# A change to a kernel

A Trainium2 kernel in Tile for eight cores. Each change is traced through the code before it is run; then its result is given, and at the end why.

## The inputs

From the reference program:

~~~python
D_MODEL = 2048
BATCH = 1
SEQ = 256
DEPTH = 2
CHUNK = 64
N_META = 16
D_FF = 4 * D_MODEL
MIX_WIDTH = D_MODEL
POOL_WIDTH = MIX_WIDTH // 2
POOL_WINDOWS = (2, 4, 8, 16)
POOL_GROUP = POOL_WIDTH // len(POOL_WINDOWS)
SSM_WIDTH = MIX_WIDTH - POOL_WIDTH
SSM_GROUP_CH = 16
SSM_GROUPS = SSM_WIDTH // SSM_GROUP_CH
SSM_STATE = 64
DT_MIN = 0.001
DT_MAX = 0.1
HEAD_DIM = 128
N_HEADS = D_MODEL // HEAD_DIM
N_KV_HEADS = 4
KV_GROUP = N_HEADS // N_KV_HEADS
IDX_HEADS = 16
IDX_DIM = 64
ROPE_THETA = 500000.0
ROPE_FRAC = 4
TOPK_MAX = 256
Q_BLOCK = 128
EPS = 1e-6
N_EVEN = (DEPTH + 1) // 2
N_ODD = DEPTH // 2
Q_W = N_HEADS * HEAD_DIM
KV_W = N_KV_HEADS * HEAD_DIM
IQ_W = IDX_HEADS * IDX_DIM
C_IN_WIDTH = Q_W + 2 * KV_W + IQ_W + IDX_DIM + IDX_HEADS
kernel_name = 'hybrid_pool_s5_dsa_block'
_drawn_inputs = setup_float32
def setup_float32(seed: int = 0) -> dict:
    key = jax.random.key(0)
    ks = jax.random.split(key, 24)
    f32 = jnp.float32
    def nrm(k, shape, s):
        return jax.random.normal(k, shape, f32) * s
    n_idx = jnp.arange(SSM_STATE, dtype=f32)
    return {
        'x': nrm(ks[0], (BATCH, SEQ, D_MODEL), 1.0),
        'meta': nrm(ks[1], (N_META, D_MODEL), 1.0),
        'norm_g': 1.0 + nrm(ks[2], (DEPTH, 4, D_MODEL), 0.02),
        'ab_w_in': nrm(ks[3], (N_EVEN, D_MODEL, MIX_WIDTH), D_MODEL ** -0.5),
        'pool_w': nrm(ks[4], (N_EVEN, len(POOL_WINDOWS), POOL_GROUP, POOL_GROUP), POOL_GROUP ** -0.5),
        'pool_scale': 1.0 + nrm(ks[5], (N_EVEN, POOL_WIDTH), 0.02),
        's5_lambda_re': -0.5 + nrm(ks[6], (N_EVEN, SSM_GROUPS, SSM_STATE), 0.01),
        's5_lambda_im': math.pi * n_idx + nrm(ks[7], (N_EVEN, SSM_GROUPS, SSM_STATE), 0.01),
        's5_log_dt': jax.random.uniform(ks[8], (N_EVEN, SSM_GROUPS), f32, math.log(DT_MIN), math.log(DT_MAX)),
        's5_b_re': nrm(ks[9], (N_EVEN, SSM_GROUPS, SSM_STATE, SSM_GROUP_CH), (2.0 * SSM_GROUP_CH) ** -0.5),
        's5_b_im': nrm(ks[10], (N_EVEN, SSM_GROUPS, SSM_STATE, SSM_GROUP_CH), (2.0 * SSM_GROUP_CH) ** -0.5),
        's5_c_re': nrm(ks[11], (N_EVEN, SSM_GROUPS, SSM_GROUP_CH, SSM_STATE), (2.0 * SSM_STATE) ** -0.5),
        's5_c_im': nrm(ks[12], (N_EVEN, SSM_GROUPS, SSM_GROUP_CH, SSM_STATE), (2.0 * SSM_STATE) ** -0.5),
        's5_d': nrm(ks[13], (N_EVEN, SSM_GROUPS, SSM_GROUP_CH), 1.0),
        's5_w_glu': nrm(ks[14], (N_EVEN, SSM_WIDTH, SSM_WIDTH), SSM_WIDTH ** -0.5),
        'ab_w_out': nrm(ks[15], (N_EVEN, MIX_WIDTH, D_MODEL), MIX_WIDTH ** -0.5),
        'c_w_in': nrm(ks[16], (N_ODD, D_MODEL, C_IN_WIDTH), D_MODEL ** -0.5),
        'c_w_out': nrm(ks[17], (N_ODD, Q_W, D_MODEL), Q_W ** -0.5),
        'mlp_w1': nrm(ks[18], (DEPTH, D_MODEL, D_FF), D_MODEL ** -0.5),
        'mlp_w2': nrm(ks[19], (DEPTH, D_FF, D_MODEL), D_FF ** -0.5),
    }
def setup_float32(seed=0):
    import zlib
    import numpy as np
    out = dict(_drawn_inputs(seed))
    spreads = {}
    factors = {}
    for name, (base, spread) in spreads.items():
        noise = np.random.default_rng([zlib.crc32(name.encode()), seed]).standard_normal(out[name].shape)
        drawn = base * np.exp(spread * noise) if base else spread * noise
        out[name] = __import__('jax').numpy.asarray(drawn.astype(out[name].dtype))
    for name, factor in factors.items():
        out[name] = (out[name] * factor).astype(out[name].dtype)
    return out
def setup_inputs():
    return {k: jnp.asarray(v).astype(jnp.bfloat16) for k, v in setup_float32(0).items()}
~~~

## The kernel

This version passes the check below. Parts that the changes do not touch are left out, as marked.

~~~python
import math
import numpy as np
import ml_dtypes
from concourse import mybir
import concourse.bass as bass
AF = mybir.ActivationFunctionType
OP = mybir.AluOpType
AX = mybir.AxisListType
bf = mybir.dt.bfloat16
hf = mybir.dt.float16
f32 = mybir.dt.float32
ALL = ("core_a", "core_b", "hbm")
G8 = [list(range(8))]
NB = ml_dtypes.bfloat16
T, TX, NM, KT = 272, 256, 16, 16
EPS = 1e-6
NC = 68
L = 4
def input_shard_spec():
    return {
        "x": (None, ALL, None),
        "meta": (ALL, None),
# ... lines 23 to 37 left out
def exch_pos():
    pos = []
    for h in range(2):
        for r in range(8):
            pos.append(2 * r + h)
            pos += [16 + 32 * r + 16 * h + j for j in range(16)]
    return np.array(pos)
def constants():
# ... lines 46 to 57 left out
    for d in (128, 64):
# ... lines 59 to 66 left out
        tabs += [np.tile(c, (128 // d, 1)), np.tile(s, (128 // d, 1))]
    cb = np.concatenate([ident, p128, p64], axis=1).astype(NB)
    ct = np.concatenate(tabs, axis=1).astype(np.float16)
    idx = np.concatenate([np.arange(L + 1), L * np.arange(NC)]).astype(np.float32)
    cf = np.tile(idx[None, :], (128, 1)).astype(np.float32)
    pg = np.zeros((4, 128, 3, T), np.float32)
# ... lines 73 to 96 left out
def kernel(tc, ins, outs):
    from contextlib import ExitStack
    with ExitStack() as st:
        _kernel(tc, ins, outs, st)
def _kernel(tc, ins, outs, st):
    nc = tc.nc
    V, S, P, PE, SP = nc.vector, nc.scalar, nc.gpsimd, nc.tensor, nc.sync
    st.enter_context(tc.manual_schedule())
    pool = st.enter_context(tc.sbuf_pool(name="sb", bufs=1))
    wk = st.enter_context(tc.sbuf_pool(name="wk", bufs=2))
# ... lines 107 to 109 left out
    def ps(dt=f32):
        cnt[0] += 1
        return pp.tile([128, 512 if dt == f32 else 1024], dt, name=f"ps{cnt[0]}", tag="ps")
    early = tc.sbuf_pool(name="early", bufs=1)
    cur = [early.__enter__()]
    def sb(shape, dt, name, tag=None):
        return cur[0].tile(shape, dt, name=name, tag=tag or name)
    def keep(shape, dt, name):
        return pool.tile(shape, dt, name=name)
    def mm(out, l, r, start, stop, **k):
        PE.matmul(out, l, r, start=start, stop=stop, **k)
    fz = pool.tile([128, 512], hf, name="fz")
    fbank = fp.tile([128, 512], f32, name="fbank")
    def fill(n):
        for _ in range(n):
            PE.matmul(fbank[:], fz[:, 0:128], fz[:], start=True, stop=True)
    tog = [0]
    def evac(out, in_):
        tog[0] += 1
        if tog[0] % 2:
            V.tensor_copy(out, in_)
        else:
            S.copy(out, in_)
    cb_n, ct_n, cf_n, pg_n, al_n, sl_n = constants()
    cb_d = nc.inline_tensor(cb_n, name="k_cb")
# ... lines 135 to 146 left out
    wp = w2t[:, 5:7, :].rearrange("p a b -> p (a b)").rearrange("p (k c) -> p k c", k=KT)
    wg = w2t[:, 7, 0:1024].rearrange("p (k c) -> p k c", k=8)
    pw = w2t[:, 7, 1024:1280].rearrange("p (k c) -> p k c", k=2)
    cf = sb([128, L + 1 + NC], f32, "cf")
    ngraw = keep([128, 128], bf, "ngraw")
    lamraw = sb([8, 128], bf, "lamraw")
# ... lines 153 to 155 left out
    S.dma_start(out=xown[0:32, :], in_=ins["x"][0])
    S.dma_start(out=xown[32:34, :], in_=ins["meta"][:, :])
    S.dma_start(out=cb[:, 0:128], in_=cb_d[:, 0:128])
    ldv = ins["s5_log_dt"].rearrange("o (j e) -> o e j", e=2)
    for e in range(2):
        P.dma_start(out=ldt[64 * e : 64 * e + 64, :], in_=ldv[:, e, :].to_broadcast([64, 4]))
    P.dma_start(out=cf[:], in_=cf_d[:, :])
    for ri, b in enumerate(("s5_b_re", "s5_b_im")):
        P.dma_start(out=braw[:, ri, :, :], in_=ins[b][0].rearrange("(j e) n c -> (e n) j c", e=2))
    SP.dma_start(out=lamraw[0:4, :], in_=ins["s5_lambda_re"].rearrange("o (j e) n -> (o j) (e n)", e=2))
    SP.dma_start(out=lamraw[4:8, :], in_=ins["s5_lambda_im"].rearrange("o (j e) n -> (o j) (e n)", e=2))
    SP.dma_start(out=ngraw[:], in_=ins["norm_g"].rearrange("l i (k p) -> (l i k) p", p=128))
    wiv = ins["ab_w_in"][0].rearrange("(k p) c -> p k c", p=128)
    for ks in (slice(0, 8), slice(8, 16)):
        SP.dma_start(out=ws[:, ks, :], in_=wiv[:, ks, bass.ds(pid * 128 + 1024, 128)])
        if ks.start == 0:
            for ri, c in enumerate(("s5_c_re", "s5_c_im")):
                SP.dma_start(out=craw[:, ri, 0, :], in_=ins[c][0].rearrange("g c n -> (g c) n"))
    dcol = sb([128, 1], bf, "dcol")
    SP.dma_start(out=dcol[:], in_=ins["s5_d"].rearrange("o g c -> (g c) o"))
# ... lines 176 to 181 left out
    def gate(ap):
        i = ngate[0]
        ngate[0] += 1
        w = 2 if ap.dtype == f32 else 1
        o = gate_t[0:1, 2 * i : 2 * i + w]
        SP.dma_start(out=o.bitcast(ap.dtype) if ap.dtype != hf else o, in_=ap)
    loads = []
    def pump(ap, n=1):
        if loads:
            gate(ap)
        for _ in range(n):
            if loads:
                loads.pop(0)()
    def add(out, in_):
        loads.append(lambda: SP.dma_start(out=out, in_=in_))
    def load_w1(l):
        v = ins["mlp_w1"][l].rearrange("(k p) c -> p k c", p=128)
        for q in range(8):
            add(w1t[:, 2 * q : 2 * q + 2, :], v[:, 2 * q : 2 * q + 2, :])
    def load_w2(l):
        v = ins["mlp_w2"][l].rearrange("(k p) c -> p k c", p=128)
        for q in range(8):
            add(w2t[:, q, :], v[:, q, :])
    ident = cb[:, 0:128]
    p128 = cb[:, 128:256]
# ... lines 207 to 209 left out
    )
    ybuf = keep([128, 8, T], hf, "ybuf")
    rsb2 = keep([128, 2, 8, KT * 17], hf, "rsb2")
    rsb = [rsb2[:, h] for h in range(2)]
# ... lines 214 to 221 left out
    obuf = [obuf2[:, 2048 * h : 2048 * h + 2048].rearrange("p (r f) -> p r f", r=8) for h in range(2)]
    shared = [t[:] for t in [ybuf, rsb2, scb, mbuf, agb2, rbuf2]]
    cc = st.enter_context(tc.collective(replica_groups=G8, shared_outs=shared, sems=44))
    sem = iter(cc.sems)
    def a2a(out, in_, pat="R p S f -> S p R f", later=None):
        s = next(sem)
        inc = cc.remote_dma_broadcast_einops(out, in_, remote_sem=s, rearrange=pat)
        if later is None:
            cc.wait_inc(s, inc, acquire=[out])
        else:
            later.append((s, inc, out))
    def gather(out, in_, pat="R p f -> S p R f"):
        s = next(sem)
        inc = cc.remote_dma_broadcast_einops(out, in_, remote_sem=s, repeat=pat)
        cc.wait_inc(s, inc, acquire=[out])
    V.memset(fz[:], 0.0)
    epsc = keep([128, 1], f32, "epsc")
    V.memset(epsc[:], EPS)
    warm = keep([1, 4], f32, "warm")
    S.activation(warm[:, 3:4], epsc[0:1, :], AF.Exp)
    dt = sb([128, 4], f32, "dt")
    S.activation(dt[:], ldt[:], AF.Exp)
# ... lines 244 to 261 left out
    PE.transpose(gps[:, 0:128], ngraw[:], ident)
    fill(7)
    lam = sb([128, 2, 4], f32, "lam")
    V.tensor_copy(lam[:].rearrange("p a b -> p (a b)"), lps[:, 0:8])
    dl = sb([128, 2, 4], f32, "dl")
    V.tensor_tensor(dl[:], lam[:], dt[:].unsqueeze(1).to_broadcast([128, 2, 4]), op=OP.mult)
    marg = sb([128, 4, L + 1], f32, "marg")
    V.tensor_tensor(
        marg[:],
        dl[:, 0, :].unsqueeze(2).to_broadcast([128, 4, L + 1]),
        cf[:, 0 : L + 1].unsqueeze(1).to_broadcast([128, 4, L + 1]),
        op=OP.mult,
    )
# ... lines 275 to 278 left out
    MAGIC = 1.5 * 2**23
    def turns(eng, lo, n, tag):
        a_ = sb([128, 2, 4, n], f32, f"ang{tag}")
        eng.tensor_tensor(
            a_[:, 1],
            dlp[:].unsqueeze(2).to_broadcast([128, 4, n]),
            cf[:, lo : lo + n].unsqueeze(1).to_broadcast([128, 4, n]),
            op=OP.mult,
        )
        eng.tensor_scalar(a_[:, 0], a_[:, 1], 0.25, None, op0=OP.add)
        yield a_
        r_ = sb([128, 2, 4, n], f32, f"rnd{tag}")
        eng.tensor_scalar(r_[:], a_[:], MAGIC, MAGIC, op0=OP.add, op1=OP.subtract)
        eng.tensor_tensor(a_[:], a_[:], r_[:], op=OP.subtract)
        yield a_
    small = turns(V, 0, L + 1, "s")
    next(small)
    ang = next(small)
    trig = sb([128, 2, 4, L + 1], f32, "trig")
    S.activation(trig[:], ang[:], AF.Sin, scale=6.283185)
    gT = keep([128, 2, 4, KT], f32, "gT")
    V.tensor_copy(gT[:].rearrange("p a b c -> p (a b c)"), gps[:, 0:128])
    big = turns(P, L + 1, NC, "b")
    next(big)
    xv = ops_[:, 0:544].rearrange("p (k i) -> p k i", i=34)
    xx = xv[:, :, 0:32].rearrange("p k (h j) -> p h k j", h=2)
    xm = xv[:, :, 32:34].rearrange("p k h -> p h k")
    xs = sb([128, 2, KT, 17], hf, "xs")
    g0 = gT[:, 0, 0, :].unsqueeze(1)
    V.tensor_tensor(xs[:, :, :, 0], xm, g0.to_broadcast([128, 2, KT]), op=OP.mult)
    for h in range(2):
        V.tensor_tensor(
            xs[:, h, :, 1:17], xx[:, h], g0[:, 0].unsqueeze(2).to_broadcast([128, KT, 16]), op=OP.mult
        )
        gather(agb[h], xs[:, h].rearrange("p k j -> p (k j)"))
    sqx = sb([128, 2, KT, 17], bf, "sqx")
    S.activation(sqx[:, :, :, 1:17], xx, AF.Square)
    S.activation(sqx[:, :, :, 0], xm, AF.Square)
    S.copy(craw[:, :, 1, :], craw[:, :, 0, :])
    angb = next(big)
    xms = ps()
    for k in range(KT):
        mm(xms[:, 0:34], mean1[:], sqx[:, :, k, :], k == 0, k == KT - 1)
    xr = sb([128, 2, 17], f32, "xr")
    S.activation(xr[:].rearrange("p h j -> p (h j)"), xms[:, 0:34], AF.Sqrt, bias=epsc[:])
    cps = ps(bf)
    for ri in range(2):
        PE.transpose(cps[:, ri * 128 : ri * 128 + 128], craw[:, ri].rearrange("p d n -> p (d n)"), ident)
    tcnt = [0]
    def tt(a, b, op, shape=(128, 4), eng=None, dt_=f32):
        tcnt[0] += 1
        o = sb(list(shape), dt_, f"tt{tcnt[0]}")
        (eng or V).tensor_tensor(o[:], a, b, op=op)
        return o
    sq2 = tt(lam[:], lam[:], OP.mult, (128, 2, 4))
    den = tt(sq2[:, 0], sq2[:, 1], OP.add)
    V.reciprocal(den[:], den[:])
    lamd = tt(lam[:], den[:].unsqueeze(1).to_broadcast([128, 2, 4]), OP.mult, (128, 2, 4))
    pw2 = sb([128, 2, 4, L + 1], f32, "pw2")
    V.tensor_tensor(pw2[:], mag[:].unsqueeze(1).to_broadcast([128, 2, 4, L + 1]), trig[:], op=OP.mult)
    pw_re, pw_im = pw2[:, 0], pw2[:, 1]
    z2 = sb([128, 2, 4], f32, "z2")
    V.tensor_scalar(z2[:, 0], pw2[:, 0, :, 1], 1.0, None, op0=OP.subtract)
    V.tensor_copy(z2[:, 1], pw2[:, 1, :, 1])
    fa = tt(z2[:], lamd[:, 0].unsqueeze(1).to_broadcast([128, 2, 4]), OP.mult, (128, 2, 4))
    fb = tt(z2[:], lamd[:, 1].unsqueeze(1).to_broadcast([128, 2, 4]), OP.mult, (128, 2, 4))
    fre = tt(fa[:, 0], fb[:, 1], OP.add)
    fim = tt(fa[:, 1], fb[:, 0], OP.subtract)
    B4 = (128, 2, 4, 16)
    bx = tt(braw[:], fre[:].unsqueeze(1).unsqueeze(3).to_broadcast(list(B4)), OP.mult, B4)
    by = tt(braw[:], fim[:].unsqueeze(1).unsqueeze(3).to_broadcast(list(B4)), OP.mult, B4)
    bre = tt(bx[:, 0], by[:, 1], OP.subtract, (128, 4, 16))
    bim = tt(bx[:, 1], by[:, 0], OP.add, (128, 4, 16))
    V.reciprocal(xr[:], xr[:])
    gather(rbuf2[:].rearrange("p r h j -> p r (h j)"), xr[:].rearrange("p h j -> p (h j)"))
    def powers(t, n):
        return t[:, :, 0:n].rearrange("p j k -> p k j").unsqueeze(3).to_broadcast([128, n, 4, 16])
    def over_k(t, n):
        return t.unsqueeze(1).to_broadcast([128, n, 4, 16])
    gate(xr[0:1, 0, 0:1])
    SP.dma_start(out=wp, in_=wiv[:, :, bass.ds((pid // 2) * 256, 256)])
    SP.dma_start(out=cb[:, 128:], in_=cb_d[:, 128:])
    SP.dma_start(out=ctb[:], in_=ct_d[:, :])
    SP.dma_start(out=pgt[:].rearrange("p a b -> p (a b)"), in_=pg_d[bass.ds((pid // 2) * 128, 128), :])
    SP.dma_start(out=pw, in_=ins["pool_w"][0, 0].rearrange("(k p) c -> p k c", p=128))
    SP.dma_start(out=wg, in_=ins["s5_w_glu"][0].rearrange("(k p) c -> p k c", p=128))
    for i in range(2):
        SP.dma_start(out=wo[:, i, :], in_=ins["ab_w_out"][0][bass.ds(pid * 128 + 1024 * i, 128), :])
    load_w1(0)
    load_w2(0)
    for _ in range(1):
        loads.pop(0)()
    dec = sb([128, 2, 4, NC], f32, "dec")
    for i in range(2):
        P.tensor_copy(dec[:, i], mag[:, :, L : L + 1].to_broadcast([128, 4, NC]))
    P.memset(dec[:, :, :, 0], 0.0)
    cn = sb([128, 2, 4, 16], f32, "cn")
    cpv = cps[:, 0:256].rearrange("p (i j e c) -> p i j e c", i=2, j=4, e=2)
    for e in range(2):
        r = slice(64 * e, 64 * e + 64)
        S.copy(cn[r, 0], cpv[r, 0, :, e, :])
        S.mul(cn[r, 1], cpv[r, 1, :, e, :], -1.0)
    trigb = sb([128, 2, 4, NC], f32, "trigb")
    S.activation(trigb[:], angb[:], AF.Sin, scale=6.283185)
    hres = keep([128, 2, KT, 17], f32, "hres")
    S.copy(hres[:, :, :, 1:17], xx)
    S.copy(hres[:, :, :, 0], xm)
    cs16 = sb([128, 2, 4, NC], hf, "cs16")
    S.copy(cs16[:], trigb[:])
    C4 = (128, L + 1, 4, 16)
    q1 = tt(powers(pw_re, L + 1), over_k(cn[:, 0], L + 1), OP.mult, C4, P)
    q2 = tt(powers(pw_im, L + 1), over_k(cn[:, 1], L + 1), OP.mult, C4, P)
    q3 = tt(powers(pw_re, L + 1), over_k(cn[:, 1], L + 1), OP.mult, C4, P)
    q4 = tt(powers(pw_im, L + 1), over_k(cn[:, 0], L + 1), OP.mult, C4, P)
    for e in range(2):
        r = slice(64 * e, 64 * e + 64)
        P.tensor_tensor(caexp[r, 0, :, :, e, :], q1[r], q2[r], op=OP.add)
        P.tensor_tensor(caexp[r, 1, :, :, e, :], q3[r], q4[r], op=OP.subtract)
    W4 = (128, L, 4, 16)
    m1 = tt(powers(pw_re, L), over_k(bre[:], L), OP.mult, W4)
    m2 = tt(powers(pw_im, L), over_k(bim[:], L), OP.mult, W4)
    m3 = tt(powers(pw_re, L), over_k(bim[:], L), OP.mult, W4)
    m4 = tt(powers(pw_im, L), over_k(bre[:], L), OP.mult, W4)
    for e in range(2):
        r = slice(64 * e, 64 * e + 64)
        V.tensor_tensor(wexp[r, 0, :, :, e, :], m1[r], m2[r], op=OP.subtract)
        V.tensor_tensor(wexp[r, 1, :, :, e, :], m3[r], m4[r], op=OP.add)
    av = [agb[h].rearrange("p r (k j) -> p r k j", k=KT) for h in range(2)]
    fill(2)
    ups = ps()
    for h in range(2):
        for k in range(KT):
            mm(ups[:, 136 * h : 136 * h + 136], ws[:, k, :], av[h][:, :, k, :], k == 0, k == KT - 1)
    wl = sb([128, 2, L, 128], hf, "wl")
    wps = [ps(hf), ps(hf)]
    for ri in range(2):
        for k in range(L):
            o = k * 128
            PE.transpose(wps[ri][:, o : o + 128], wexp[:, ri, k].rearrange("p j e c -> p (j e c)"), identh[:])
    us = sb([128, NC, L], hf, "us")
    usf = us[:].rearrange("p c s -> p (c s)")
    def to_natural(dst, h):
        m_ = dst[:, 0:16].rearrange("p (r h) -> p h r", h=2)[:, h]
        x_ = dst[:, 16:T].rearrange("p (r h j) -> p h r j", r=8, h=2)[:, h]
        return m_, x_
    for h in range(2):
        m_, x_ = to_natural(usf, h)
        uv = ups[:, 136 * h : 136 * h + 136].rearrange("p (r j) -> p r j", r=8)
        V.tensor_tensor(m_, uv[:, :, 0], rbuf[h][:, :, 0], op=OP.mult)
        V.tensor_tensor(x_, uv[:, :, 1:17], rbuf[h][:, :, 1:17], op=OP.mult)
    V.tensor_copy(wl[:, 0].rearrange("p k m -> p (k m)"), wps[0][:, 0:512])
    S.copy(wl[:, 1].rearrange("p k m -> p (k m)"), wps[1][:, 0:512])
    S.activation(warm[:, 0:1], epsc[0:1, :], AF.Gelu_apprx_tanh)
    dcf = sb([128, 1], f32, "dcf")
    V.tensor_copy(dcf[:], dcol[:])
    dd = sb([128, 128], hf, "dd")
    V.tensor_scalar(dd[:], ident, dcf[:, 0:1], None, op0=OP.mult)
    pscf = sb([128, 1], f32, "pscf")
    V.tensor_copy(pscf[:], pscol[:])
    gsc = sb([128, 2, 4, NC], hf, "gsc")
    cosr, sinr = trigb[:, 0], trigb[:, 1]
    sps = []
    for j in range(4):
        s_ = ps()
        sps.append(s_)
        for ri in range(2):
            for s in range(L):
                mm(
                    s_[:, ri * NC : (ri + 1) * NC],
                    wl[32 * j : 32 * j + 32, ri, L - 1 - s, :],
                    us[32 * j : 32 * j + 32, :, s],
                    s == 0,
                    s == L - 1,
                    tile_position=(32 * j, 0),
                )
    upT = sb([128, 2, 2, 136], hf, "upT")
    ups2 = []
    def pool_in(c):
        tp = ps()
        ups2.append(tp)
        for h in range(2):
            for k in range(KT):
                mm(tp[:, 136 * h : 136 * h + 136], wp[:, k, c * 128 : c * 128 + 128], av[h][:, :, k, :], k == 0, k == KT - 1)
    pool_in(0)
    kps = ps()
    for j in range(4):
        for ri in range(2):
            mm(
                kps[32 * j : 32 * j + 32, 0 : L * 32],
                wexp[:, ri, 0, j].rearrange("p e c -> p (e c)"),
                caexp[:, ri, 0:L, j].rearrange("p k e c -> p k (e c)"),
                ri == 0,
                ri == 1,
                tile_position=(0, 32 * j),
            )
    for j in range(4):
        r = slice(32 * j, 32 * j + 32)
        S.copy(kl[r, :, 32 * j : 32 * j + 32], kps[r, 0 : L * 32].rearrange("p (k m) -> p k m", k=L))
    wrot = sb([128, 2, 4, NC], f32, "wrot")
    for j in range(4):
        v = sps[j][:, 0 : 2 * NC].rearrange("p (i c) -> p i c", i=2)
        t1 = wk.tile([128, 2, NC], f32, name="t1")
        t2 = wk.tile([128, 2, NC], f32, name="t2")
        V.tensor_tensor(t1[:], v, cosr[:, j, :].unsqueeze(1).to_broadcast([128, 2, NC]), op=OP.mult)
        V.tensor_tensor(t2[:], v, sinr[:, j, :].unsqueeze(1).to_broadcast([128, 2, NC]), op=OP.mult)
        V.tensor_tensor(wrot[:, 0, j, :], t1[:, 0, :], t2[:, 1, :], op=OP.add)
        V.tensor_tensor(wrot[:, 1, j, :], t1[:, 1, :], t2[:, 0, :], op=OP.subtract)
    V.tensor_tensor_scan(
        gsc[:].rearrange("p i j c -> p (i j c)"),
        dec[:].rearrange("p i j c -> p (i j c)"),
        wrot[:].rearrange("p i j c -> p (i j c)"),
        0.0,
        op0=OP.mult,
        op1=OP.add,
    )
    hst = sb([128, 2, 4, NC], hf, "hst")
    u1 = sb([128, 2, 4, NC], hf, "u1")
    u2 = sb([128, 2, 4, NC], hf, "u2")
    V.tensor_tensor(u1[:], gsc[:], cs16[:, 0].unsqueeze(1).to_broadcast([128, 2, 4, NC]), op=OP.mult)
    V.tensor_tensor(u2[:], gsc[:], cs16[:, 1].unsqueeze(1).to_broadcast([128, 2, 4, NC]), op=OP.mult)
    V.tensor_tensor(hst[:, 0], u1[:, 0], u2[:, 1], op=OP.subtract)
    V.tensor_tensor(hst[:, 1], u1[:, 1], u2[:, 0], op=OP.add)
    yps = ps()
    yv = yps[:, 0:T].rearrange("p (c s) -> p c s", s=L)
    mm(yv, dd[:], us[:], True, False, skip_group_check=True)
    for lag in range(L):
        mm(yv[:, :, lag:L], kl[:, lag, :], us[:, :, 0 : L - lag], False, False, skip_group_check=True)
    for s in range(L):
        for j in range(4):
            for ri in range(2):
                mm(
                    yv[32 * j : 32 * j + 32, 1:NC, s],
                    caexp[:, ri, s + 1, j].rearrange("p e c -> p (e c)"),
                    hst[:, ri, j, 0 : NC - 1],
                    False,
                    s == L - 1 and ri == 1,
                    tile_position=(0, 32 * j),
                    skip_group_check=True,
                )
    ysend = sb([128, 2, 8, 17], hf, "ysend")
    for h in range(2):
        m_, x_ = to_natural(yps, h)
        S.activation(ysend[:, h, :, 0], m_, AF.Gelu_apprx_tanh)
        S.activation(ysend[:, h, :, 1:17], x_, AF.Gelu_apprx_tanh)
    gather(ybuf[:], ysend[:].rearrange("p h r j -> p (h r j)"))
    pump(ysend[0:1, 0, 0, 0:1], 4)
    pool_in(1)
    for c in range(2):
        for h in range(2):
            V.tensor_tensor(
                upT[:, c, h, :].rearrange("p (r j) -> p r j", r=8),
                ups2[c][:, 136 * h : 136 * h + 136].rearrange("p (r j) -> p r j", r=8),
                rbuf[h],
                op=OP.mult,
            )
    utok = sb([128, 3, 256], hf, "utok")
    tp = ps(hf)
    for c in range(2):
        uf = upT[:, c].rearrange("p h n -> p (h n)")
        for t, n in ((0, 128), (1, 128), (2, 16)):
            PE.transpose(tp[0:n, 256 * t + 128 * c : 256 * t + 128 * c + 128], uf[:, 128 * t : 128 * t + n], identh[:])
    S.copy(utok[:, 0:2, :].rearrange("p a b -> p (a b)"), tp[:, 0:512])
    S.copy(utok[0:16, 2, :], tp[0:16, 512:768])
    fill(3)
    diff = sb([128, 2, T], hf, "diff")
    for c in range(2):
        tp = ps()
        cs = slice(c * 128, c * 128 + 128)
        mm(tp[:, 0:T], utok[:, 0, cs], pgt[:, 0, :], True, False)
        mm(tp[:, 0:T], utok[:, 1, cs], pgt[:, 1, :], False, False)
        mm(tp[:, 0:T], utok[0:16, 2, cs], pgt[0:16, 2, :], False, True)
        evac(diff[:, c, :], tp[:, 0:T])
    yhalf = sb([128, T], hf, "yhalf")
    V.tensor_scalar(yhalf[:], ysend[:].rearrange("p h r j -> p (h r j)"), 0.5, None, op0=OP.mult)
    fill(3)
    zps = ps()
    for r in range(8):
        mm(zps[:, 0:T], wg[:, r, :], ybuf[:, r, :], r == 0, r == 7)
    tp = ps()
    for c in range(2):
        mm(tp[:, 0:T], pw[:, c, :], diff[:, c, :], c == 0, c == 1)
    ypool = sb([128, T], hf, "ypool")
    V.tensor_scalar(ypool[:], tp[:, 0:T], pscf[:, 0:1], None, op0=OP.mult)
    th = sb([128, T], hf, "th")
    S.activation(th[:], zps[:, 0:T], AF.Tanh, scale=0.5)
    yg = sb([128, T], hf, "yg")
    V.scalar_tensor_tensor(yg[:], th[:], 1.0, yhalf[:], op0=OP.add, op1=OP.mult)
    S.activation(warm[:, 1:2], epsc[0:1, :], AF.Sqrt)
    def run(main, *sides):
        sides = list(sides)
        n = 0
        for _ in main:
            n += 1
            for it in sides:
                if n >= it[0]:
                    next(it[1], None)
        for it in sides:
            for _ in it[1]:
                pass
    def groups(n, g):
        return [(i, min(g, n - i)) for i in range(0, n, g)]
    def project(h, nt, kts, lhs, rhs, recv, tag, pumps=(), cuts=(KT,), split=False):
        n = 8 * nt
        c0, later = 0, []
        send = wk.tile([128, 8, KT, nt], hf, name=f"send{tag}", tag="send")
        gs = groups(KT, 512 // n)
        if split:
            m0, g = gs.pop()
            gs += [(m0, g - g // 2), (m0 + g - g // 2, g // 2)]
        for m0, g in gs:
            t_ = ps()
            for i in range(g):
                for k in range(kts):
                    mm(t_[:, i * n : (i + 1) * n], lhs(k, m0 + i), rhs(k), k == 0, k == kts - 1)
                if i < g - 1:
                    yield
            ov = send[:, :, m0 : m0 + g, :].rearrange("p s m j -> p m s j")
            iv = t_[:, 0 : g * n].rearrange("p (m s j) -> p m s j", m=g, s=8)
            evac(ov, iv)
            if m0 in pumps:
                pump(send[0:1, 0, m0, 0:1], pumps[m0])
            if m0 + g in cuts:
                c1 = m0 + g
                a2a(
                    recv[:, :, c0 * nt : c1 * nt],
                    send[:, :, c0:c1, :].rearrange("p s m j -> p s (m j)"),
                    later=later,
                )
                c0 = c1
            if m0 + g == KT:
                for s_, inc, out in later:
                    cc.wait_inc(s_, inc, acquire=[out])
            yield
    last = [None]
    def gains(l, gi):
        return gT[:, l, gi, :].unsqueeze(2)
    def rsqrt(src, nt, tag):
        r_ = wk.tile([128, nt], f32, name=f"r{tag}", tag="r", bufs=4)
        S.activation(r_[:], src, AF.Sqrt, bias=epsc[:])
        V.reciprocal(r_[:], r_[:])
        return r_
    def residual(
        h, nt, recv, l, gi, res, hn, tag, nxt=None, out=None, rout=None, pads=2, lp=(0, 0), cuts=(KT,), gcuts=(KT,)
    ):
        S3 = [128, KT, nt]
        def parts(c):
            return [(a, b, [128, b - a, nt]) for a, b in zip((0,) + tuple(c), c)]
        if nxt:
            gg = wk.tile([128, KT], f32, name=f"gg{tag}", tag="gg")
            V.tensor_tensor(gg[:], gT[:, l, gi, :], gT[:, nxt[0], nxt[1], :], op=OP.mult)
            rg = wk.tile(S3, f32, name=f"rg{tag}", tag="rg")
            V.tensor_tensor(rg[:], res, gains(*nxt).to_broadcast(S3), op=OP.mult)
        yield
        sq = wk.tile(S3, bf, name=f"sq{tag}", tag="sq")
        mg = wk.tile(S3, f32, name=f"mg{tag}", tag="mg")
        if nxt:
            mgg = wk.tile(S3, f32, name=f"mgg{tag}", tag="mgg")
        for a, b, sh in parts(cuts):
            mp = ps()
            mv = mp[:, 0 : (b - a) * nt].rearrange("p (k j) -> p k j", j=nt)
# ... lines 639 to 641 left out
            if nxt:
                V.tensor_tensor(mgg[:, a:b], mv, gg[:, a:b].unsqueeze(2).to_broadcast(sh), op=OP.mult)
            if b < KT:
                V.tensor_tensor(mg[:, a:b], mv, gains(l, gi)[:, a:b].to_broadcast(sh), op=OP.mult)
                yield
        V.tensor_tensor(mg[:, a:b], mv, gains(l, gi)[:, a:b].to_broadcast(sh), op=OP.mult)
        yield
        t_ = ps()
# ... lines 650 to 652 left out
        if nxt:
            a_ = wk.tile(S3, hf, name=f"as{tag}", tag="as")
            for a, b, sh in parts(gcuts):
                V.tensor_tensor(mgg[:, a:b], mgg[:, a:b], r_[:].unsqueeze(1).to_broadcast(sh), op=OP.mult)
                V.tensor_tensor(a_[:, a:b], mgg[:, a:b], rg[:, a:b], op=OP.add)
                gather(out[:, :, a * nt : b * nt], a_[:, a:b].rearrange("p k j -> p (k j)"))
            if lp[0]:
                pump(a_[0:1, KT - 1, 0:1], lp[0])
            yield
            gcuts = (KT,)
        for a, b, sh in parts(gcuts):
            V.tensor_tensor(mg[:, a:b], mg[:, a:b], r_[:].unsqueeze(1).to_broadcast(sh), op=OP.mult)
            V.tensor_tensor(hn[:, a:b], mg[:, a:b], res[:, a:b], op=OP.add)
        if nxt:
            sq = wk.tile(S3, bf, name=f"sr{tag}", tag="sq")
            S.activation(sq[:], hn, AF.Square)
        yield
        for _ in range(pads):
# ... lines 671 to 679 left out
    def mlp_up(h, nt, src, rb, f_, tag, pumps=(), cuts=(0, KT)):
# ... lines 681 to 684 left out
        def part(t_, m0, i, a, b, first):
            for k in range(a, b):
                m = m0 + i
                mm(
                    t_[:, i * n : (i + 1) * n],
                    w1t[:, k, m * 128 : m * 128 + 128],
                    v[:, :, k, :],
                    k == 0 and first,
                    k == KT - 1,
                    skip_group_check=True,
                )
# ... lines 696 to 698 left out
        for q, (m0, g) in enumerate(gs):
# ... lines 700 to 704 left out
            rl = wk.tile([128, g * n], hf, name=f"rl{tag}{m0}", tag="rl", bufs=3)
            S.activation(rl[:], t_[:, 0 : g * n], AF.Relu)
            rv = rl[:].rearrange("p (m r j) -> p m r j", m=g, r=8)
            V.tensor_tensor(rv, rv, rb.unsqueeze(1).to_broadcast([128, g, 8, nt]), op=OP.mult)
            V.tensor_tensor(f_[:, m0 : m0 + g, :].rearrange("p m n -> p (m n)"), rl[:], rl[:], op=OP.mult)
            if m0 in pumps:
                pump(f_[0:1, m0, 0:1], pumps[m0])
            yield
    def mlp_down(h, nt, f_, recv, tag, pumps=(), cuts=(KT,), split=False):
        return project(
            h, nt, 8, lambda k, m: w2t[:, k, m * 128 : m * 128 + 128], lambda k: f_[:, k, :], recv, tag, pumps, cuts, split
        )
    def each(*gens):
        for g in gens:
            yield from g
    def drain(*gens):
        run(each(*gens))
    def chains(a, b):
        next(a)
        fill(1)
        next(a)
        fill(2)
        next(a)
        fill(2)
        next(b), next(a)
        fill(2)
        next(b), next(b)
        fill(3)
    def after_r(n):
        pump(last[0], n)
        yield
    w0 = []
    for h in range(2):
        hs = slice(136 * h, 136 * h + 136)
        srcs = (ypool, yg)
        w0.append(
            project(
                h, 17, 2, lambda k, m: wo[:, k, m * 128 : m * 128 + 128], lambda k, hs=hs: srcs[k][:, hs], rsb[h],
                f"a{h}", ({}, {15: 1})[h], ((9, KT), (KT,))[h],
            )
# ... lines 745 to 762 left out
    cwo = sb([128, 2, 2048], bf, "cwo")
    half_k = [slice(0, 8), slice(8, 16)]
    for ks in half_k:
        add(cqi[:, ks], cw[:, ks, bass.ds(pid * 128 + 3072, 128)])
    add(cki[:, :, 0, :], cw[:, :, 4096:4160])
    add(cwi[:], cw[:, :, 4160:4176])
    for i in range(2):
        for ks in half_k:
            add(ckv[:, ks, i, :], cw[:, ks, bass.ds((pid // 2) * 128 + 2048 + 512 * i, 128)])
    for ks in half_k:
        add(cq[:, ks], cw[:, ks, bass.ds(pid * 256, 256)])
    selx = sb([128, 80], f32, "selx")
    sel = selx[:, 0:64].rearrange("p (a b) -> p a b", a=2)
    add(selx[:], sl_d[:, :])
    add(alt[:], al_d[bass.ds(pid * 32, 32), :])
    for k in range(2):
        add(cwo[:, k, :], ins["c_w_out"][0, k * 128 : k * 128 + 128, :])
    load_w1(1)
    load_w2(1)
    ff = [wk.tile([128, 8, 136], hf, name=f"f0{h}", tag="f") for h in range(2)]
# ... lines 783 to 795 left out
    def proj(h, w, meta, t_=None):
        t_ = t_ or ps()
        lo = 0 if meta else 1
        n = 8 * (17 - lo)
        for k in range(KT):
            mm(t_[:, 0:n], w(k), av[h][:, :, k, lo:17], k == 0, k == KT - 1)
        return t_[:, 0:n].rearrange("p (r j) -> p r j", r=8)
    def rope(dst, src, perm, ct, st_, n, tag, mid=None):
        t_ = ps()
        mm(t_[:, 0 : 8 * n], perm, src, True, True)
        a_ = wk.tile([128, 8, n], hf, name=f"ro{tag}", tag=f"ro{n}")
        b_ = wk.tile([128, 8, n], hf, name=f"rb{tag}", tag=f"rb{n}")
        V.tensor_tensor(a_[:], src, ct, op=OP.mult)
        if mid:
            mid()
        V.tensor_tensor(b_[:], t_[:, 0 : 8 * n].rearrange("p (r j) -> p r j", r=8), st_, op=OP.mult)
        V.tensor_tensor(dst, a_[:], b_[:], op=OP.add)
    kiT = sb([128, 2, 8, 17], hf, "kiT")
    qiT = sb([128, 2, 8, 16], hf, "qiT")
# ... lines 815 to 818 left out
    raw17 = lambda n_: wk.tile([128, 8, 17], hf, name=n_, tag="raw17", bufs=3)
    raw16 = lambda n_: wk.tile([128, 8, 16], hf, name=n_, tag="raw16", bufs=3)
    def indexer(h):
# ... lines 822 to 826 left out
        xq = raw16(f"xqi{h}")
        S.copy(xq[:], t_)
        rope(kiT[:, h], xk[:], p64, c64[:, h], s64[:, h], 17, f"ki{h}")
        yield
# ... lines 831 to 833 left out
        wt = wk.tile([16, 128], hf, name=f"wt{h}", tag="wt")
        S.copy(wt[:], t_[0:16, 0:128])
        if h == 1:
            relus(0)
# ... lines 838 to 843 left out
        PE.transpose(t_[:, 0:16], wt[:], identh[0:16, 0:16])
        S.copy(wi[:, h, :], t_[:, 0:16])
        yield
    def keys(h):
        t_ = proj(h, lambda k: ckv[:, k, 0, :], True)
        x_ = raw17(f"xk{h}")
        V.tensor_tensor(x_[:], t_, rbuf[h], op=OP.mult)
        yield
        t_ = proj(h, lambda k: ckv[:, k, 1, :], True)
        V.tensor_tensor(vT[:, h], t_, rbuf[h], op=OP.mult)
        rope(kT[:, h], x_[:], p128, c128[:, h], s128[:, h], 17, f"k{h}")
        yield
    sc = 128 ** -0.5
    def queries(h):
        xs_ = []
        for e in range(2):
            t_ = proj(h, lambda k: cq[:, k, e * 128 : e * 128 + 128], False)
            x_ = raw16(f"xq{h}{e}")
            V.scalar_tensor_tensor(x_[:], t_, sc, rbuf[h][:, :, 1:17], op0=OP.mult, op1=OP.mult)
            xs_.append(x_)
            yield
        for e in range(2):
            rope(qT[:, e, h], xs_[e][:], p128, c128[:, h, :, 1:17], s128[:, h, :, 1:17], 16, f"q{h}{e}")
        yield
# ... lines 868 to 872 left out
    def relus(h):
        for e in (1, 0):
            t_ = ps()
            r = slice(64 * e, 64 * e + 64)
            mm(t_[:, 0:T], qiT[r, h].rearrange("p r j -> p (r j)"), kif[r, :], True, True, tile_position=(64 * e, 0))
            x_ = wk.tile([128, T], f32, name=f"sr{h}{e}", tag=f"sr{e}")
            if e:
                S.activation(x_[:], t_[:, 0:T], AF.Relu)
                rl[h, 1] = x_
            else:
                rl[h, 0] = (x_, t_)
    def scale1(h):
        x1 = rl[h, 1][:]
        S.activation(x1, x1, AF.Copy, scale=wsel[:, h, 1:2])
    def heads(h):
        V.tensor_copy(wsel[:, h, :], wi[:, h, bass.ds(pv * 2, 2)])
    def first_head(h):
        x_, t_ = rl[h, 0]
        V.tensor_scalar(x_[:], t_[:, 0:T], 0.0, wsel[:, h, 0:1], op0=OP.max, op1=OP.mult)
    def scores(h):
        x0, x1 = rl[h, 0][0][:], rl[h, 1][:]
        if h:
            V.scalar_tensor_tensor(scs[:, h, :], x1, wsel[:, h, 1:2], x0, op0=OP.mult, op1=OP.add)
        else:
            P.tensor_tensor(scs[:, h, :], x1, x0, op=OP.add)
    q0 = queries(0)
    def one(g):
        next(g)
        yield
# ... lines 902 to 910 left out
    a2a(scb[:].rearrange("p h f -> p (h f)"), scs[:].rearrange("p h f -> p (h f)"), "R (S p) f -> S (R p) f")
    pump(scs[0:1, 1, 0:1], 6)
    def best():
        t_ = ps()
        mm(t_[0:32, 0:T], ident32[0:32, 0:32], alt[:], True, False)
        fill(2)
        for h in range(2):
            mm(t_[0:32, 0:T], sel[:, h, :], scb[:, h, :], False, h == 1)
        work = sb([32, T], f32, "work")
        cur_ = t_[0:32, 0:T]
        for i in range(8):
            m8 = wk.tile([32, 8], f32, name="m8")
# ... lines 923 to 929 left out
        for h in range(2):
            gather(mbuf[:, h, :], mask[16 * h : 16 * h + 16, :], "R p f -> S (R p) f")
        pump(mask[0:1, 0:1], 4)
        yield
    oT = [sb([128, 2, 128], hf, f"oT{h}") for h in range(2)]
    kf = kT[:].rearrange("p h r j -> p (h r j)")
    HE = [(h, e) for h in range(2) for e in range(2)]
    lg = {}
    def logits(h):
        for e in range(2):
            t_ = ps()
            lg[h, e] = t_
            mm(t_[:, 0:T], qT[:, e, h].rearrange("p r j -> p (r j)"), kf, True, False)
        yield
    def queries1():
        h = 1
        xs_ = []
        for e in range(2):
            t_ = proj(h, lambda k: cq[:, k, e * 128 : e * 128 + 128], False)
            x_ = raw16(f"xq{h}{e}")
            xs_.append((x_, t_))
        ct, st_ = c128[:, h, :, 1:17], s128[:, h, :, 1:17]
        for x_, t_ in xs_:
# ... lines 953 to 955 left out
        for e in range(2):
            fill(6 - 5 * e)
            t_ = ps()
            mm(t_[:, 0:128], p128, xs_[e][0][:], True, True)
            a_ = wk.tile([128, 8, 16], hf, name=f"ro1{e}", tag="ro16")
            b_ = wk.tile([128, 8, 16], hf, name=f"rb1{e}", tag="rb16")
            ab.append((a_, b_))
            V.tensor_tensor(a_[:], xs_[e][0][:], ct, op=OP.mult)
            yield
            V.tensor_tensor(b_[:], t_[:, 0:128].rearrange("p (r j) -> p r j", r=8), st_, op=OP.mult)
            yield
        for e in range(2):
            V.tensor_tensor(qT[:, e, h], ab[e][0][:], ab[e][1][:], op=OP.add)
            yield
    h2 = [keep([128, KT, 16], f32, f"h2{h}") for h in range(2)]
# ... lines 971 to 986 left out
    for i in range(4):
        PE.transpose(vps[0:68, i * 128 : i * 128 + 128], vf[:, i * 68 : i * 68 + 68], identh[:])
    S.copy(vtok[:].rearrange("p i d -> p (i d)"), vps[0:68, 0:512])
    q1 = queries1()
    for _ in range(2):
        next(bs), next(bs)
    run(bs, (1, q1))
    drain(logits(0))
    fill(7)
    drain(logits(1))
    fill(4)
    for h, e in HE:
        mm(lg[h, e][:, 0:T], ident, mbuf[:, h, :], False, True)
    fill(6)
    prs, nms, sms = {}, {}, {}
    for h, e in HE:
        nm = wk.tile([128, 1], f32, name=f"nm{h}{e}", tag="nm", bufs=4)
        V.tensor_reduce(nm[:], lg[h, e][:, 0:T], axis=AX.X, op=OP.max, negate=True)
        pr = wk.tile([128, T], hf, name=f"pr{h}{e}", tag="pr", bufs=4)
        sm = wk.tile([128, 1], f32, name=f"sm{h}{e}", tag="sm", bufs=4)
# ... lines 1007 to 1012 left out
    for h, e in HE:
        tp = ps(hf)
        for i in range(4):
            PE.transpose(tp[0:68, i * 128 : i * 128 + 128], prs[h, e][:, i * 68 : i * 68 + 68], identh[:])
        pts[h, e] = (tp, wk.tile([68, 4, 128], hf, name=f"pt{h}{e}", tag="pt", bufs=4))
    def weighted(h):
        for e in range(2):
            tp, pt = pts[h, e]
            (V.tensor_copy, S.copy)[e](pt[:].rearrange("p i d -> p (i d)"), tp[0:68, 0:512])
        for e in range(2):
            t_ = ps()
            for i in range(4):
                mm(t_[:, 0:128], vtok[:, i, :], pts[h, e][1][:, i, :], i == 0, i == 3)
            (V.tensor_copy, S.copy)[e](oT[h][:, e, :], t_[:, 0:128])
        yield
    def c_out(h):
        return project(h, 16, 2, lambda k, m: cwo[:, k, m * 128 : m * 128 + 128], lambda k: oT[h][:, k, :], rsc[h], f"k{h}", (), ((8, KT), (KT,))[h], h == 1)
    drain(weighted(0))
    rs = rs2
    run(c_out(0), (3, weighted(1)))
    S.activation(warm[:, 2:3], prs[1, 1][0:1, 0:1], AF.Sqrt)
    drain(c_out(1))
    ff = [wk.tile([128, 8, 128], hf, name=f"f1{h}", tag="f") for h in range(2)]
# ... lines 1036 to 1041 left out
    def finish(h):
        hb = wk.tile([128, KT, 16], bf, name=f"hb{h}", tag="hb")
# ... lines 1044 to 1048 left out
        hp = wk.tile([128, 2, 16, 8], bf, name=f"hp{h}", tag="hp")
        V.tensor_copy(hp[:].rearrange("p t j b -> p b t j"), hb[:].rearrange("p (b t) j -> p b t j", t=2))
        flip(t_, hp, ident)
        ot = wk.tile([128, 256], bf, name=f"ot{h}", tag="ot")
        S.copy(ot[:], t_[:, 0:256])
        for q in range(2):
            store(h, ot, 2, q, lambda h=h, q=q: SP.dma_start(out=oview(h, 2, q), in_=osrc(h, 2, q)))
        yield
    def flip(t_, src, idn):
        for i in range(2):
            PE.transpose(t_[:, i * 128 : i * 128 + 128], src[:, i].rearrange("p j b -> p (j b)"), idn)
    def oview(h, n, q):
        ov = outs[0][0].rearrange("(r h j) (b f) -> h (j b) r f", r=8, h=2, b=8)[h]
        return ov[128 // n * q : 128 // n * (q + 1)]
    def osrc(h, n, q):
        return obuf[h][128 // n * q : 128 // n * (q + 1)]
    def store(h, ot, n, q, then):
        gather(osrc(h, n, q), ot[128 // n * q : 128 // n * (q + 1), :])
        loads.append(then)
    hh = wk.tile([128, 2, 16, 8], hf, name="hh", tag="hh")
    def last_half():
        h = 1
        gl = gains(1, 3)
        fill(1)
        t_ = ps(hf)
        flip(t_, hh, identh[:])
        h2t = wk.tile([128, 256], hf, name="h2t", tag="h2t")
        V.tensor_copy(h2t[:], t_[:, 0:256])
        fill(2)
        sq = wk.tile([128, KT, 16], bf, name="sqz", tag="sq")
        mg = wk.tile([128, 2, 16, 8], hf, name="mgz", tag="mgz")
        mgv = mg[:].rearrange("p t j b -> p b t j")
        cut = ((0, 12), (12, KT))
        for a, b in cut:
# ... lines 1083 to 1101 left out
        r_ = wk.tile([128, 1], f32, name="rz", tag="rz")
        pick = wk.tile([128, 16], f32, name="pick", tag="pick")
# ... lines 1104 to 1108 left out
        ot = wk.tile([128, 256], bf, name="ot1", tag="ot")
# ... lines 1110 to 1123 left out
~~~

## The check

Each version is built for the chip and then run in the instruction-level simulator with its race detector on. The run must end, and the outputs must be finite and agree with the reference within bounds. A version can fail by a data race, a semaphore race, a deadlock, NaN or inf, wrong values, a read of memory that it has not written, or a refusal by the build. The simulator fills memory that was never written with NaN and refuses most reads of bytes that still belong to an earlier tile. Tile gives a tile its slot at its first write; tiles of one tag take their slots in the order in which the code first writes them, while other ready work may be reordered; a deadlock over slots is found when the kernel is built. The race detector takes semaphore waits and drains, with what follows from them, as order. Queue order serves between TensorE's matmuls and transposes, except in the row-tile case below; on another engine it does not order a compute instruction's write after an earlier compute instruction's read, whatever the distance. It also counts as data races, when nothing orders them, two engines on one PSUM bank and 32-partition quadrant, reads included; two matmuls from different row tiles of one tiling mode into one bank and quadrant; and two Pool instructions in which different Q7 cores both read or both write the same 16 partitions, the cores being counted from each operand's start partition. A wait on an engine's compute instruction covers its earlier compute instructions. Most reads of SBUF or PSUM bytes last written under another tensor's name are refused, padding included.

## Change 1, to the kernel above

~~~diff
--- before.py
+++ after.py
@@ -366,8 +366,6 @@
         SP.dma_start(out=wo[:, i, :], in_=ins["ab_w_out"][0][bass.ds(pid * 128 + 1024 * i, 128), :])
     load_w1(0)
     load_w2(0)
-    for _ in range(1):
-        loads.pop(0)()
     dec = sb([128, 2, 4, NC], f32, "dec")
     for i in range(2):
         P.tensor_copy(dec[:, i], mag[:, :, L : L + 1].to_broadcast([128, 4, NC]))
@@ -438,28 +436,31 @@
     gsc = sb([128, 2, 4, NC], hf, "gsc")
     cosr, sinr = trigb[:, 0], trigb[:, 1]
     sps = []
-    for j in range(4):
+    for jp in range(2):
         s_ = ps()
         sps.append(s_)
-        for ri in range(2):
-            for s in range(L):
-                mm(
-                    s_[:, ri * NC : (ri + 1) * NC],
-                    wl[32 * j : 32 * j + 32, ri, L - 1 - s, :],
-                    us[32 * j : 32 * j + 32, :, s],
-                    s == 0,
-                    s == L - 1,
-                    tile_position=(32 * j, 0),
-                )
+        for j in (2 * jp, 2 * jp + 1):
+            for ri in range(2):
+                o = (2 * (j % 2) + ri) * NC
+                for s in range(L):
+                    mm(
+                        s_[:, o : o + NC],
+                        wl[32 * j : 32 * j + 32, ri, L - 1 - s, :],
+                        us[32 * j : 32 * j + 32, :, s],
+                        s == 0,
+                        s == L - 1,
+                        tile_position=(32 * j, 0),
+                    )
     upT = sb([128, 2, 2, 136], hf, "upT")
     ups2 = []
-    def pool_in(c):
-        tp = ps()
-        ups2.append(tp)
-        for h in range(2):
+    def pool_in(c, hs=(0, 1)):
+        if 0 in hs:
+            ups2.append(ps())
+        tp = ups2[c]
+        for h in hs:
             for k in range(KT):
                 mm(tp[:, 136 * h : 136 * h + 136], wp[:, k, c * 128 : c * 128 + 128], av[h][:, :, k, :], k == 0, k == KT - 1)
-    pool_in(0)
+    pool_in(0, (0,))
     kps = ps()
     for j in range(4):
         for ri in range(2):
@@ -474,15 +475,21 @@
     for j in range(4):
         r = slice(32 * j, 32 * j + 32)
         S.copy(kl[r, :, 32 * j : 32 * j + 32], kps[r, 0 : L * 32].rearrange("p (k m) -> p k m", k=L))
+    pool_in(0, (1,))
     wrot = sb([128, 2, 4, NC], f32, "wrot")
-    for j in range(4):
-        v = sps[j][:, 0 : 2 * NC].rearrange("p (i c) -> p i c", i=2)
-        t1 = wk.tile([128, 2, NC], f32, name="t1")
-        t2 = wk.tile([128, 2, NC], f32, name="t2")
-        V.tensor_tensor(t1[:], v, cosr[:, j, :].unsqueeze(1).to_broadcast([128, 2, NC]), op=OP.mult)
-        V.tensor_tensor(t2[:], v, sinr[:, j, :].unsqueeze(1).to_broadcast([128, 2, NC]), op=OP.mult)
-        V.tensor_tensor(wrot[:, 0, j, :], t1[:, 0, :], t2[:, 1, :], op=OP.add)
-        V.tensor_tensor(wrot[:, 1, j, :], t1[:, 1, :], t2[:, 0, :], op=OP.subtract)
+    sh = [128, 2, 2, NC]
+    rot = []
+    for jp in range(2):
+        v = sps[jp][:, 0 : 4 * NC].rearrange("p (j i c) -> p i j c", j=2, i=2)
+        js = slice(2 * jp, 2 * jp + 2)
+        t1 = wk.tile(sh, f32, name="t1", tag="rg")
+        t2 = wk.tile(sh, f32, name="t2", tag="mg")
+        rot.append((js, t1, t2))
+        V.tensor_tensor(t1[:], v, cosr[:, js, :].unsqueeze(1).to_broadcast(sh), op=OP.mult)
+        V.tensor_tensor(t2[:], v, sinr[:, js, :].unsqueeze(1).to_broadcast(sh), op=OP.mult)
+    for js, t1, t2 in rot:
+        V.tensor_tensor(wrot[:, 0, js, :], t1[:, 0], t2[:, 1], op=OP.add)
+        V.tensor_tensor(wrot[:, 1, js, :], t1[:, 1], t2[:, 0], op=OP.subtract)
     V.tensor_tensor_scan(
         gsc[:].rearrange("p i j c -> p (i j c)"),
         dec[:].rearrange("p i j c -> p (i j c)"),
@@ -521,7 +528,7 @@
         S.activation(ysend[:, h, :, 0], m_, AF.Gelu_apprx_tanh)
         S.activation(ysend[:, h, :, 1:17], x_, AF.Gelu_apprx_tanh)
     gather(ybuf[:], ysend[:].rearrange("p h r j -> p (h r j)"))
-    pump(ysend[0:1, 0, 0, 0:1], 4)
+    pump(ysend[0:1, 0, 0, 0:1], 5)
     pool_in(1)
     for c in range(2):
         for h in range(2):
@@ -539,7 +546,14 @@
             PE.transpose(tp[0:n, 256 * t + 128 * c : 256 * t + 128 * c + 128], uf[:, 128 * t : 128 * t + n], identh[:])
     S.copy(utok[:, 0:2, :].rearrange("p a b -> p (a b)"), tp[:, 0:512])
     S.copy(utok[0:16, 2, :], tp[0:16, 512:768])
-    fill(3)
+    yhalf = sb([128, T], hf, "yhalf")
+    V.tensor_scalar(yhalf[:], ysend[:].rearrange("p h r j -> p (h r j)"), 0.5, None, op0=OP.mult)
+    zps = ps()
+    for r in range(8):
+        mm(zps[:, 0:T], wg[:, r, :], ybuf[:, r, :], r == 0, r == 7)
+    th = sb([128, T], hf, "th")
+    S.activation(th[:], zps[:, 0:T], AF.Tanh, scale=0.5)
+    yg = sb([128, T], hf, "yg")
     diff = sb([128, 2, T], hf, "diff")
     for c in range(2):
         tp = ps()
@@ -547,23 +561,15 @@
         mm(tp[:, 0:T], utok[:, 0, cs], pgt[:, 0, :], True, False)
         mm(tp[:, 0:T], utok[:, 1, cs], pgt[:, 1, :], False, False)
         mm(tp[:, 0:T], utok[0:16, 2, cs], pgt[0:16, 2, :], False, True)
-        evac(diff[:, c, :], tp[:, 0:T])
-    yhalf = sb([128, T], hf, "yhalf")
-    V.tensor_scalar(yhalf[:], ysend[:].rearrange("p h r j -> p (h r j)"), 0.5, None, op0=OP.mult)
-    fill(3)
-    zps = ps()
-    for r in range(8):
-        mm(zps[:, 0:T], wg[:, r, :], ybuf[:, r, :], r == 0, r == 7)
+        (V.tensor_copy, S.copy)[c](diff[:, c, :], tp[:, 0:T])
+    V.scalar_tensor_tensor(yg[:], th[:], 1.0, yhalf[:], op0=OP.add, op1=OP.mult)
+    S.activation(warm[:, 1:2], epsc[0:1, :], AF.Sqrt)
+    fill(2)
     tp = ps()
     for c in range(2):
         mm(tp[:, 0:T], pw[:, c, :], diff[:, c, :], c == 0, c == 1)
     ypool = sb([128, T], hf, "ypool")
     V.tensor_scalar(ypool[:], tp[:, 0:T], pscf[:, 0:1], None, op0=OP.mult)
-    th = sb([128, T], hf, "th")
-    S.activation(th[:], zps[:, 0:T], AF.Tanh, scale=0.5)
-    yg = sb([128, T], hf, "yg")
-    V.scalar_tensor_tensor(yg[:], th[:], 1.0, yhalf[:], op0=OP.add, op1=OP.mult)
-    S.activation(warm[:, 1:2], epsc[0:1, :], AF.Sqrt)
     def run(main, *sides):
         sides = list(sides)
         n = 0
~~~

### Trace

1. The hunks in order.
   - Prologue: the ungated `for _ in range(1): loads.pop(0)()` goes. It touches the `loads` list, `w1t` and the SP queue.
   - State matmuls: four PSUM tiles `s_` become two, each holding two `j`. Offset `o = (2 * (j % 2) + ri) * NC`, row tiles `(32 * j, 0)`.
   - `pool_in` takes `hs`. Half 0 of `ups2[0]` is written before `kps`, half 1 after the `kl` copies are emitted.
   - Rotation: `t1`, `t2` become `[128, 2, 2, 68]` f32 under wk tags "rg" and "mg". `wrot` is written by pairs of `j`.
   - `pump(ysend..., 4)` becomes 5.
   - `yhalf`, `zps`, `th` and the `yg` allocation move ahead of `diff`. `fill(3)` twice goes, `fill(2)` comes.
   - `evac(diff...)` becomes fixed engines. `yg` and the Sqrt warm-up move ahead of the `ypool` matmul.

2. Loads. Previously one load was popped in the prologue and the pump popped four, so five had left after the `ysend` pump. Now the pump pops five. `load_w1(0)` adds eight entries first, so these are `w1t` pieces 0 to 4 in both versions, and no `w2t` piece that would overlay `wp`, `wg` or `pw` is among them. The number of `gate` calls is unchanged, so `ngate` indices do not move. The first piece is merely issued later, behind the gate on `ysend`. This closes.

3. State matmuls, by hand.
   - jp=0: one tile `s_`, one 2 KiB bank, 512 f32 columns.
   - j=0: ri=0 gives o=0, columns 0:68; ri=1 gives o=68, columns 68:136.
   - j=1: o=136 and 204, up to column 272.
   - jp=1: j=2 gives o=0 and 68, j=3 gives 136 and 204, in the second bank.
   - 272 columns fit in 512, so bounds hold. Each group runs s=0 (start) to s=3 (stop) before the next begins.

4. Does a later start destroy an earlier sum in the shared bank? j=1's `s == 0` clears the written bits of the whole bank in all four quadrants, but by then the j=0 groups are at their stop. Bits are cleared, not data, and no j=0 matmul follows that would add. If the instructions were serial the values would stand.

5. Are they serial? The operand `wl[32 * j : 32 * j + 32, ...]` has 32 contraction rows starting at partition 32j, and `tile_position=(32 * j, 0)` puts it in row group j. The stationary slice has 128 columns, so the output covers partitions 0 to 127, all four quadrants. Thus j=0, ri=1, s=3 writes columns 68:136 of bank X from row tile 0. The next instruction, j=1, ri=0, s=0, writes columns 136:204 of the same bank X from row tile 32. The columns differ, but the bank and all quadrants are the same.

6. What orders those two?
   - Both are TensorE instructions with nothing printed between them: the inner loops contain only `mm` calls.
   - Inputs `wl` come from the V and S copies, and `us` from the V products over all partitions. Those producers precede both matmuls and do not depend on j=0's result. Any wait for them is on V or S work that does not imply that the j=0 matmul is complete.
   - No reader of `s_` comes between; the first is the rotation's V product, after all eight groups of the pair.
   - The Trainium skill's PSUM page says different row tiles cannot access one bank at the same time and that software must synchronise them. Two such writes of one tiling mode into one bank × quadrant raise the collision error, or at 1-2 columns give silently wrong sums.
   - The check takes queue order between TensorE instructions as order except across row tiles of one tiling mode. Tile leaves queue order only for two TensorE instructions, and the skip is not cured by sharing one tile.
   - Finding: j=0 against j=1 in the first bank, and j=2 against j=3 in the second, are unordered conflicting writes. The earlier form gave every j its own `s_`, so every row tile had its own bank. That separation is what the hunk removed.

7. Does a matmul's start-to-finish order rescue this? The Trainium skill's TensorE page reports that matmuls complete in program order, yet it also has row tiles running concurrently, about 4 ns apart, with distinct row groups. Overlap is therefore the very behaviour, and completion order does not keep the two writes out of one bank at once.

8. `pool_in`. `pool_in(0, (0,))` appends `ups2[0]` and writes columns 0:136; `pool_in(0, (1,))` uses `ups2[0]` and writes 136:272. Both use full 128-row operands, so there are no row tiles. Half 1's start clears bits after half 0 has stopped. `pool_in(1)` takes the default and appends index 1. The reader `upT` follows both halves. `kps` uses `(0, 32 * j)`: one row tile with different column tiles on separate quadrants, so it is not the same case.

9. Rotation. `v` is columns 0:272 viewed as (j i c) and permuted to `p i j c`, matching o = (2·(j%2)+i)·68. `cosr[:, js, :]` is [128, 2, 68], broadcast over i. `t1[:, 0]` is [128, 2, 68], against `wrot[:, 0, js, :]`. The signs match the former formulas. One PSUM input per V instruction is legal.
   Tag sizes: 4·68·4 = 1088 bytes. `rg` and `mg` in `residual` are 16·17·4 = 1088 bytes at nt=17, so there is no growth. Two tiles per tag sit in two slots, both read before any `residual` tile, so no slot cycle appears.

10. Glu reordering. `zps` reads `ybuf` behind the gather's `acquire`. `th` reads `zps`. `yhalf` reads `ysend`. `yg` is written after `th` and `yhalf`, each under its own name. `diff` is f16 from V and S. `evac` loses two calls, which keeps the parity of `tog`. The pool holding the PSUM slots is among lines left out, but each new tile's consumers come ahead of reuse in emission order, and two fewer `s_` banks are held.

11. Weighing. Loads, tags, shapes, halves of `ups2` and the glu order all hold. The row-tile sharing of one bank does not depend on schedule: the unordered pair is present in every one. The values would be right if serial, and nothing printed suggests a build refusal. The forecast is a data race on PSUM, first between the last j=0 matmul and the first j=1 matmul of the jp=0 tile.

Verdict before the run: it fails with a data race (chance of passing: 4 in 100).

### Result

The version failed with a data race.

~~~text
concourse.bass_interp.WorkerRaceCondition: Worker process crashed during simulation: 4 (exit code 1), 7 (exit code 1), 8 (exit code 1)
Worker 4 raised bass_rust.PsumBankConflict: PSUM bank conflict (core 3): PE WRITE(ps9_404) and the earlier PE WRITE(ps9_404) both use PSUM bank 5, partitions 0-31, and nothing orders them: the earlier instruction is PE instruction #186 and engine PE is only synchronized with PE instructions through #170. PSUM collision: two Tensor Engine matmuls from different row tiles (stationary operands at SBUF partitions 0 and 32, tiling mode 32x128) write the same PSUM bank quadrant (partitions 0-127 and 0-127) without ordering. The PE array runs different row tiles of one tiling mode concurrently; on tr [cut]
Prior Instruction I-412 :  PE Matmult out=[dt.float32@ps9_404_set+68:[[512, 128], [1, 68]]] in=[dt.float16@us_389_set+3:[[272, 32], [4, 68]], dt.float16@wl_378_set+512:[[1024, 32], [1, 128]]] start_tensor_calc=False stop_tensor_calc=True tile_size=(32, 128) tile_position=(0, 0) ldweights=False  layer=timed_kernel
Current Instruction I-413 :  PE Matmult out=[dt.float32@ps9_404_set+136:[[512, 128], [1, 68]]] in=[dt.float16@us_389_set+8704:[[272, 32], [4, 68]], dt.float16@wl_378_set+33152:[[1024, 32], [1, 128]]] start_tensor_calc=True stop_tensor_calc=False tile_size=(32, 128) tile_position=(32, 0) ldweights=False  layer=timed_kernel
Prior Instruction Traceback:
File "kernel.py", line 100, in kernel
_kernel(tc, ins, outs, st)
File "kernel.py", line 446, in _kernel
mm(
File "kernel.py", line 120, in mm
PE.matmul(out, l, r, start=start, stop=stop, **k)
~~~

## Trying a fix

Step 6 found this fault. In `ps9_404`, PE I-412 writes from offset 68 (j=0, position (0, 0)) and I-413 from 136 (j=1, position (32, 0)), both in bank 5. PE is synchronized only through #170, before #186. Each j needs its own `s_`. The message is cut after "on tr".

~~~diff
--- before.py
+++ after.py
@@ -437,19 +437,17 @@
     cosr, sinr = trigb[:, 0], trigb[:, 1]
     sps = []
-    for jp in range(2):
+    for j in range(4):
         s_ = ps()
         sps.append(s_)
-        for j in (2 * jp, 2 * jp + 1):
-            for ri in range(2):
-                o = (2 * (j % 2) + ri) * NC
-                for s in range(L):
-                    mm(
-                        s_[:, o : o + NC],
-                        wl[32 * j : 32 * j + 32, ri, L - 1 - s, :],
-                        us[32 * j : 32 * j + 32, :, s],
-                        s == 0,
-                        s == L - 1,
-                        tile_position=(32 * j, 0),
-                    )
+        for ri in range(2):
+            for s in range(L):
+                mm(
+                    s_[:, ri * NC : (ri + 1) * NC],
+                    wl[32 * j : 32 * j + 32, ri, L - 1 - s, :],
+                    us[32 * j : 32 * j + 32, :, s],
+                    s == 0,
+                    s == L - 1,
+                    tile_position=(32 * j, 0),
+                )
     upT = sb([128, 2, 2, 136], hf, "upT")
     ups2 = []
@@ -481,11 +479,13 @@
     rot = []
     for jp in range(2):
-        v = sps[jp][:, 0 : 4 * NC].rearrange("p (j i c) -> p i j c", j=2, i=2)
         js = slice(2 * jp, 2 * jp + 2)
         t1 = wk.tile(sh, f32, name="t1", tag="rg")
         t2 = wk.tile(sh, f32, name="t2", tag="mg")
         rot.append((js, t1, t2))
-        V.tensor_tensor(t1[:], v, cosr[:, js, :].unsqueeze(1).to_broadcast(sh), op=OP.mult)
-        V.tensor_tensor(t2[:], v, sinr[:, js, :].unsqueeze(1).to_broadcast(sh), op=OP.mult)
+        for i in range(2):
+            j = 2 * jp + i
+            v = sps[j][:, 0 : 2 * NC].rearrange("p (i c) -> p i c", i=2)
+            V.tensor_tensor(t1[:, :, i, :], v, cosr[:, j, :].unsqueeze(1).to_broadcast([128, 2, NC]), op=OP.mult)
+            V.tensor_tensor(t2[:, :, i, :], v, sinr[:, j, :].unsqueeze(1).to_broadcast([128, 2, NC]), op=OP.mult)
     for js, t1, t2 in rot:
         V.tensor_tensor(wrot[:, 0, js, :], t1[:, 0], t2[:, 1], op=OP.add)
~~~

Each row tile again writes its own live PSUM tile, as in the passing kernel. The products fill both j halves of `t1` and `t2`, so the paired additions, the `rg` and `mg` tags and every other hunk stay. Two more banks are held than in the failing version, but no more than four state tiles before. The main risk is a second fault behind the early stop, in the glu order, the split `pool_in` or the delayed load; nothing printed shows one. Chance of passing: 88 in 100.

The patched version passed the check.

The pass confirms that the fault is gone: the patch cures it by giving each `j` its own bank, with no added wait. "Each j needs its own `s_`" was stricter than the rule: a wait between the matmuls of the two row tiles would also have ordered them. The other hunks passed with it, none tested alone, and the patched version was not run on a chip. Given up are the two shared state tiles and the paired PSUM reads: four products become eight. The paired additions and the tags "rg" and "mg" stay. The other printed row-tile matmuls, in `relus`, already take one `ps()` each.

## Why change 1 failed

The rule comes from the check and the Trainium skill's PSUM page: matmuls from different row tiles of one tiling mode may not write one bank and quadrant at once, whatever their columns, and queue order does not separate them. Before the change, `s_ = ps()` inside the loop over `j` gave each row tile its own bank.

A chip would be harmed: the same page measured error 1004 for such writes at 4 or more fp32 columns per matmul, and these have 68. This kernel on a chip: not run.

The trace in hindsight. Steps 5 and 6 decided it, and the pair they name is the one reported.

Step 6 miscounts in "all eight groups of the pair": a pair has four accumulation groups (two `j` by two `ri`, 16 matmuls), and eight is the count over both pairs. The finding does not turn on it.

Step 10's "two fewer `s_` banks are held" is true of the failing version (two for four), but it is offered for the reuse of slots, whose pool is left out, so that closing rests on an unseen line. The patched version holds four state tiles and passed, so the slots suffice without that saving.

Step 7 holds: the matmuls finish in program order yet overlap.

The patched version also keeps the split `pool_in`, the five-load pump, the reordered glu and, from step 9, the tags, the temporaries and the paired additions; its pass settles those for the simulator. The view of two `j` in one PSUM tile and the products that read it are gone from it and were not reached in the failing run, so they stay untested.

To carry over. When matmuls with different row positions in `tile_position` are packed into one PSUM tile to save banks or Vector instructions, check that no two row tiles of one tiling mode write the same bank and quadrant without a wait or an explicit drain between them; disjoint columns do not help.
